# Gate SiLU evacuation in the background projections (`project_rest`), rebuilt from an exponential and a reciprocal

A Trainium2 kernel in Tile, reviewed for correctness before it was run.

## The reference

~~~python
import jax, jax.numpy as jnp
from jax import lax
import numpy as np
D_MODEL = 1024
BATCH = 1
SEQ = 1024
DEPTH = 2
GRID_W = 64
CTX_LEN = 256
HEAD_DIM = 64
ATTN_HEADS = (D_MODEL // 2) // HEAD_DIM
ATTN_KV_HEADS = 2
ATTN_WIDTH = ATTN_HEADS * HEAD_DIM
KV_WIDTH = ATTN_KV_HEADS * HEAD_DIM
Q_BLOCK = 128
ROPE_THETA = 10000.0
HG_DIM = 64
HG_HEADS = (D_MODEL // 4) // HG_DIM
HG_WIDTH = HG_HEADS * HG_DIM
HG_CHUNK = 64
F_MIN = 1e-30
FT_DIM = 64
FT_GROUPS = (D_MODEL // 4) // FT_DIM
FT_WIDTH = FT_GROUPS * FT_DIM
MIX_WIDTH = ATTN_WIDTH + HG_WIDTH + FT_WIDTH
PROJ_WIDTH = ATTN_WIDTH + 2 * KV_WIDTH + 5 * HG_WIDTH + FT_WIDTH
D_FF = 2816
CONV_W = 3
ALPHA = (2 * DEPTH) ** 0.25
BETA = (8 * DEPTH) ** -0.25
EPS = 1e-6
kernel_name = 'hymba_style_hgrn2_fnet_gqa_prefix_dit'
def split_proj(p):
    sizes = [ATTN_WIDTH, KV_WIDTH, KV_WIDTH, HG_WIDTH, HG_WIDTH, HG_WIDTH, HG_WIDTH, HG_WIDTH, FT_WIDTH]
    return jnp.split(p, [int(s) for s in np.cumsum(sizes)[:-1]], axis=-1)
def rms_norm(x, g):
    xf = x.astype(jnp.float32)
    y = xf * lax.rsqrt(jnp.mean(xf * xf, axis=-1, keepdims=True) + EPS)
    return (y * g.astype(jnp.float32)).astype(x.dtype)
def layer_norm(x, g, b):
    xf = x.astype(jnp.float32)
    mu = jnp.mean(xf, axis=-1, keepdims=True)
    var = jnp.mean(jnp.square(xf - mu), axis=-1, keepdims=True)
    y = (xf - mu) * lax.rsqrt(var + EPS)
    return (y * g.astype(jnp.float32) + b.astype(jnp.float32)).astype(x.dtype)
def to_heads(a, n):
    b, t, _ = a.shape
    return a.reshape(b, t, n, -1).transpose(0, 2, 1, 3)
def axial_rope(x, row, col):
    half = x.shape[-1] // 2
    nf = half // 2
    inv = ROPE_THETA ** (-jnp.arange(nf, dtype=jnp.float32) / nf)
    def rotate(xa, pos):
        ang = pos.astype(jnp.float32)[:, None] * inv
        cos = jnp.cos(ang).astype(x.dtype)
        sin = jnp.sin(ang).astype(x.dtype)
        x1, x2 = xa[..., :nf], xa[..., nf:]
        return jnp.concatenate([x1 * cos - x2 * sin, x1 * sin + x2 * cos], axis=-1)
    return jnp.concatenate([rotate(x[..., :half], row), rotate(x[..., half:], col)], axis=-1)
def group_queries(q):
    b, nh, t, hd = q.shape
    return q.reshape(b, ATTN_KV_HEADS, nh // ATTN_KV_HEADS, t, hd)
def attend(q, k, v):
    s = jnp.einsum('bhgqd,bhkd->bhgqk', q, k).astype(jnp.float32) * (HEAD_DIM ** -0.5)
    p = jax.nn.softmax(s, axis=-1).astype(v.dtype)
    return jnp.einsum('bhgqk,bhkd->bhgqd', p, v)
def latent_attention(q, k_all, v_all):
    b, kvh, g, t, hd = q.shape
    nb = t // Q_BLOCK
    qb = jnp.moveaxis(q.reshape(b, kvh, g, nb, Q_BLOCK, hd), 3, 0)
    o = lax.map(lambda qblk: attend(qblk, k_all, v_all), qb)
    return o.transpose(1, 0, 4, 2, 3, 5).reshape(b, t, kvh * g * hd)
def gla_scan(q, k, v, logf, s0, reverse):
    if reverse:
        q, k, v, logf = (jnp.flip(a, axis=2) for a in (q, k, v, logf))
    b, h, t, dk = q.shape
    n = t // HG_CHUNK
    def chunks(a):
        return a.reshape(b, h, n, HG_CHUNK, a.shape[-1]).transpose(2, 0, 1, 3, 4)
    tri = jnp.tril(jnp.ones((HG_CHUNK, HG_CHUNK), dtype=bool))[:, :, None]
    def step(state, inp):
        qc, kc, vc, lf = inp
        cum = jnp.cumsum(lf, axis=2)
        diff = cum[:, :, :, None, :] - cum[:, :, None, :, :]
        decay = jnp.where(tri, jnp.exp(jnp.where(tri, diff, 0.0)), 0.0)
        scores = jnp.einsum('bhtk,bhtsk,bhsk->bhts', qc, decay, kc)
        o = (jnp.einsum('bhts,bhsv->bhtv', scores, vc)
             + jnp.einsum('bhtk,bhkv->bhtv', qc * jnp.exp(cum), state))
        last = cum[:, :, -1, :]
        state = (jnp.exp(last)[..., None] * state
                 + jnp.einsum('bhsk,bhsv->bhkv', kc * jnp.exp(last[:, :, None, :] - cum), vc))
        return state, o
    s_final, o = lax.scan(step, s0, (chunks(q), chunks(k), chunks(v), chunks(logf)))
    o = o.transpose(1, 2, 0, 3, 4).reshape(b, h, t, v.shape[-1])
    if reverse:
        o = jnp.flip(o, axis=2)
    return o, s_final
def hgrn_qv(hq, hi):
    q = to_heads(jax.nn.silu(hq), HG_HEADS).astype(jnp.float32)
    v = to_heads(hi, HG_HEADS).astype(jnp.float32)
    return q, v
def hgrn_forget(hf, lb):
    lbh = lb.reshape(HG_HEADS, 1, HG_DIM)
    z = to_heads(hf, HG_HEADS).astype(jnp.float32)
    f = lbh + (1.0 - lbh) * jax.nn.sigmoid(z)
    logf = jnp.log(jnp.maximum(f, F_MIN))
    return logf, 1.0 - f
def hgrn_out(o, hg, g):
    b, h, t, dv = o.shape
    on = rms_norm(o.transpose(0, 2, 1, 3), g)
    gate = jax.nn.silu(hg.astype(jnp.float32)).reshape(b, t, h, dv)
    return (on * gate).reshape(b, t, h * dv).astype(hg.dtype)
def fourier_mix(u, w):
    b, t, _ = u.shape
    ug = u.reshape(b, t, FT_GROUPS, FT_DIM).astype(jnp.float32)
    z = jnp.fft.fft2(ug, axes=(1, 3), norm='ortho').real.astype(u.dtype)
    return jnp.einsum('btgc,gcd->btgd', z, w).reshape(b, t, FT_WIDTH)
def conv_ffn(h, w_up, conv_w, conv_b, w_down):
    u = h @ w_up
    up = jnp.pad(u, ((0, 0), (1, 1), (0, 0)))
    u = up[:, :-2] * conv_w[0] + up[:, 1:-1] * conv_w[1] + up[:, 2:] * conv_w[2] + conv_b
    a, g = jnp.split(u, 2, axis=-1)
    return (a * jax.nn.silu(g)) @ w_down
def setup_inputs(seed: int = 0) -> dict:
    key = jax.random.key(seed)
    ks = jax.random.split(key, 21)
    f32 = jnp.float32
    def nrm(k, shape, s):
        return jax.random.normal(k, shape, f32) * s
    return {
        'x': nrm(ks[0], (BATCH, SEQ, D_MODEL), 1.0),
        'c': nrm(ks[1], (BATCH, D_MODEL), 1.0),
        'ctx': nrm(ks[2], (BATCH, CTX_LEN, D_MODEL), 1.0),
        'c_ctx': nrm(ks[3], (D_MODEL,), 1.0),
        'w_ada': nrm(ks[4], (DEPTH, D_MODEL, 6 * D_MODEL), 0.5 * D_MODEL ** -0.5),
        'b_ada': nrm(ks[5], (DEPTH, 6 * D_MODEL), 0.02),
        'w_in': nrm(ks[6], (DEPTH, D_MODEL, PROJ_WIDTH), D_MODEL ** -0.5),
        'q_norm': 1.0 + nrm(ks[7], (DEPTH, HEAD_DIM), 0.02),
        'k_norm': 1.0 + nrm(ks[8], (DEPTH, HEAD_DIM), 0.02),
        'hg_lb': nrm(ks[9], (DEPTH, 2, HG_WIDTH), 0.5),
        'hg_norm': 1.0 + nrm(ks[10], (DEPTH, HG_DIM), 0.02),
        'ft_w': nrm(ks[11], (DEPTH, FT_GROUPS, FT_DIM, FT_DIM), FT_DIM ** -0.5),
        'w_out': nrm(ks[12], (DEPTH, MIX_WIDTH, D_MODEL), BETA * MIX_WIDTH ** -0.5),
        'ln1_g': 1.0 + nrm(ks[13], (DEPTH, D_MODEL), 0.02),
        'ln1_b': nrm(ks[14], (DEPTH, D_MODEL), 0.02),
        'w_up': nrm(ks[15], (DEPTH, D_MODEL, 2 * D_FF), D_MODEL ** -0.5),
        'conv_w': nrm(ks[16], (DEPTH, CONV_W, 2 * D_FF), CONV_W ** -0.5),
        'conv_b': nrm(ks[17], (DEPTH, 2 * D_FF), 0.02),
        'w_down': nrm(ks[18], (DEPTH, D_FF, D_MODEL), BETA * D_FF ** -0.5),
        'ln2_g': 1.0 + nrm(ks[19], (DEPTH, D_MODEL), 0.02),
        'ln2_b': nrm(ks[20], (DEPTH, D_MODEL), 0.02),
    }
def reference(x, c, ctx, c_ctx, w_ada, b_ada, w_in, q_norm, k_norm, hg_lb, hg_norm, ft_w, w_out,
              ln1_g, ln1_b, w_up, conv_w, conv_b, w_down, ln2_g, ln2_b):
    b, t, _ = x.shape
    rows = t // GRID_W
    row = jnp.repeat(jnp.arange(rows, dtype=jnp.int32), GRID_W)
    col = jnp.tile(jnp.arange(GRID_W, dtype=jnp.int32), rows)
    lb_soft = jax.nn.softmax(hg_lb.astype(jnp.float32), axis=0)
    lower = jnp.cumsum(lb_soft, axis=0) - lb_soft[:1]
    zero_state = jnp.zeros((b, HG_HEADS, HG_DIM, HG_DIM), jnp.float32)
    for l in range(DEPTH):
        need_ctx = l < DEPTH - 1
        mod = (jax.nn.silu(c) @ w_ada[l] + b_ada[l])[:, None, :]
        sh1, sc1, g1, sh2, sc2, g2 = jnp.split(mod, 6, axis=-1)
        mod_c = jax.nn.silu(c_ctx) @ w_ada[l] + b_ada[l]
        sh1c, sc1c, g1c, sh2c, sc2c, g2c = jnp.split(mod_c, 6, axis=-1)
        h = x * (1 + sc1) + sh1
        hc = ctx * (1 + sc1c) + sh1c
        q, k, v, hq, hi, hff, hfb, hg, ft = split_proj(h @ w_in[l])
        qc, kc, vc, hqc, hic, hffc, hfbc, hgc, ftc = split_proj(hc @ w_in[l])
        kc_h = rms_norm(to_heads(kc, ATTN_KV_HEADS), k_norm[l])
        vc_h = to_heads(vc, ATTN_KV_HEADS)
        q_h = axial_rope(rms_norm(to_heads(q, ATTN_HEADS), q_norm[l]), row, col)
        k_h = axial_rope(rms_norm(to_heads(k, ATTN_KV_HEADS), k_norm[l]), row, col)
        k_all = jnp.concatenate([kc_h, k_h], axis=2)
        v_all = jnp.concatenate([vc_h, to_heads(v, ATTN_KV_HEADS)], axis=2)
        attn = latent_attention(group_queries(q_h), k_all, v_all)
        lb_f, lb_b = lower[l, 0], lower[l, 1]
        qa_c, va_c = hgrn_qv(hqc, hic)
        lfc_f, kfc_f = hgrn_forget(hffc, lb_f)
        lfc_b, kfc_b = hgrn_forget(hfbc, lb_b)
        oc_f, s_f = gla_scan(qa_c, kfc_f, va_c, lfc_f, zero_state, False)
        oc_b, s_b = gla_scan(qa_c, kfc_b, va_c, lfc_b, zero_state, True)
        qa, va = hgrn_qv(hq, hi)
        lf_f, kf_f = hgrn_forget(hff, lb_f)
        lf_b, kf_b = hgrn_forget(hfb, lb_b)
        o_f, _ = gla_scan(qa, kf_f, va, lf_f, s_f, False)
        o_b, _ = gla_scan(qa, kf_b, va, lf_b, s_b, True)
        rec = hgrn_out(o_f + o_b, hg, hg_norm[l])
        four = fourier_mix(ft, ft_w[l])
        mix = jnp.concatenate([attn, rec, four], axis=-1) @ w_out[l]
        x1 = layer_norm(ALPHA * x + g1 * mix, ln1_g[l], ln1_b[l])
        ffn = conv_ffn(x1 * (1 + sc2) + sh2, w_up[l], conv_w[l], conv_b[l], w_down[l])
        x = layer_norm(ALPHA * x1 + g2 * ffn, ln2_g[l], ln2_b[l])
        if need_ctx:
            qc_h = group_queries(rms_norm(to_heads(qc, ATTN_HEADS), q_norm[l]))
            attn_c = attend(qc_h, kc_h, vc_h).transpose(0, 3, 1, 2, 4).reshape(b, ctx.shape[1], ATTN_WIDTH)
            rec_c = hgrn_out(oc_f + oc_b, hgc, hg_norm[l])
            four_c = fourier_mix(ftc, ft_w[l])
            mix_c = jnp.concatenate([attn_c, rec_c, four_c], axis=-1) @ w_out[l]
            ctx1 = layer_norm(ALPHA * ctx + g1c * mix_c, ln1_g[l], ln1_b[l])
            ffn_c = conv_ffn(ctx1 * (1 + sc2c) + sh2c, w_up[l], conv_w[l], conv_b[l], w_down[l])
            ctx = layer_norm(ALPHA * ctx1 + g2c * ffn_c, ln2_g[l], ln2_b[l])
    return x
_drawn_inputs = setup_inputs
def setup_inputs(seed=0):
    import zlib
    import numpy as np
    out = dict(_drawn_inputs(seed))
    spreads = {}
    factors = {'ctx': 8.0,
     'c_ctx': 8.0,
     'b_ada': 5.413,
     'q_norm': 8.0,
     'k_norm': 8.0,
     'hg_lb': 8.0,
     'hg_norm': 30.217,
     'conv_b': 8.0}
    for name, (base, spread) in spreads.items():
        noise = np.random.default_rng([zlib.crc32(name.encode()), seed]).standard_normal(out[name].shape)
        drawn = base * np.exp(spread * noise) if base else spread * noise
        out[name] = __import__('jax').numpy.asarray(drawn.astype(out[name].dtype))
    for name, factor in factors.items():
        out[name] = (out[name] * factor).astype(out[name].dtype)
    return out
~~~

## The kernel before

This version produced NaN or inf:

~~~text
NonfiniteError: dt.float32@pxs_3061_set:[[256, 128], [1, 256]]_acted has 3 nonfinite elements, 0.0091552734375%
~~~

Parts that the change does not touch are left out, as marked.

~~~python
from contextlib import ExitStack, nullcontext
from itertools import chain, product
import numpy as np
import concourse.bass as bass
import concourse.tile as tile
from concourse import mybir
from concourse.masks import make_identity
from concourse._compat import with_exitstack
F32 = mybir.dt.float32
F32R = mybir.dt.float32r
I32 = mybir.dt.int32
AF = mybir.ActivationFunctionType
ALU = mybir.AluOpType
AX = mybir.AxisListType
PSUM = bass.MemoryType.PSUM
P = 128
D = 1024
KD = D // P
SEQ = 1024
CTX = 256
T = CTX + SEQ
NT = T // P
NCT = CTX // P
DEPTH = 2
HD = 64
NH = 8
HG = 4
DFF = 2816
NJ = DFF // P
ALPHA = (2 * DEPTH) ** 0.25
EPS = 1e-6
F_MIN = 1e-30
GRID_W = 64
ROPE_THETA = 10000.0
NLEV = 7
P1_SHARE = 0.45
FT_SHARE = 0.03
HG_SHARE = 0.5
HG_STAGGER = 4.0
P3_FILL = 10.0
EARLY = 6
P_BUFS = {512: 10, 256: 5}
AHEAD = {"qk": 50, "max": 50, "exp": 0, "pt": 0, "split": 0, "pv": 0}
SIDE = {"p1": (0, 0), "ft": (0, 0), "hg": (0, 0)}
C_Q, C_KV, C_HQ, C_HI, C_FF, C_FB, C_HG, C_FT = 0, 512, 768, 1024, 1280, 1536, 1792, 2048
# ... lines 46 to 72 left out
def hybrid_backbone_kernel(ctx: ExitStack, tc: tile.TileContext, A: dict, out: bass.AP):
    nc = tc.nc
    def pool(name, bufs=1, **kw):
        return tc.tile_pool(name=name, bufs=bufs, reuse_waits="tile", **kw)
# ... lines 77 to 85 left out
    ident = const.tile([P, P], F32, name="ident")
    make_identity(nc, ident)
    identr = const.tile([P, P], F32R, name="identr")
    nc.scalar.copy(identr, ident)
    zcol = const.tile([P, KD], F32, name="zcol")
    nc.vector.memset(zcol, 0.0)
    mhalf = const.tile([P, KD], F32, name="mhalf")
# ... lines 93 to 96 left out
    def w_raw(src, shape, rp=None, nraw=2, tag="raw"):
        raw = (rp or wp).tile([P, 1024], F32, tag=tag, bufs=nraw, name="raw")
# ... lines 99 to 101 left out
    def w_split(src, shape, hp=None, tag="", bufs=3, eng=None, rp=None, nraw=2):
        raw, _ = w_raw(src, shape, rp, nraw)
        hp = hp or wp
        hi = hp.tile([P, 1024], F32R, tag="whi" + tag, bufs=bufs, name="whi")
        lo = hp.tile([P, 1024], F32R, tag="wlo" + tag, bufs=bufs, name="wlo")
# ... lines 107 to 122 left out
    BANKS = {"u": (0, 1, 2, 3), "d": (4, 5, 6, 7), "t": (0, 1, 2),
             "p": tuple(range(7)), "g": (7,)}
    taken = dict.fromkeys(BANKS, 0)
    def psu(shape, nm="pu", tag="u"):
        b = BANKS[tag][taken[tag] % len(BANKS[tag])]
        taken[tag] += 1
        t = ps.tile([P, 512], F32, tag=f"b{b}", bufs=1, name=nm)
# ... lines 130 to 135 left out
    def columns(pp, specs, eng=None):
        loaded = []
        for src, n, nm in specs:
            rows = pp.tile([P, P], F32, name=nm + "_rows")
# ... lines 140 to 143 left out
        for rows, n, nm in loaded:
            t = psu([P, P], "pcol", "d")
            nc.tensor.transpose(t[:, 0:n], in_=rows[0:n, :], identity=ident[0:n, 0:n])
            c = const.tile([P, n], F32, name=nm)
# ... lines 148 to 150 left out
    NF = 2 * NJ
    scol = const.tile([P, KD, 32], F32, name="scol")
    lncol, convw, convb, lbs = {}, [], [], []
    def condition_columns(pp):
        *_, cols = columns(pp, [(A["c"].rearrange("a (k p) -> (a k) p", p=P), KD, "ccol"),
                            (A["c_ctx"].rearrange("(k p) -> k p", p=P), KD, "cccol")])
        nc.vector.memset(scol, 0.0)
        nc.scalar.activation(out=scol[:, :, 0], in_=cols["ccol"], func=AF.Silu)
        nc.scalar.activation(out=scol[:, :, 1], in_=cols["cccol"], func=AF.Silu)
    def parameter_columns(pp):
        lns = ("ln1_g", "ln1_b", "ln2_g", "ln2_b")
# ... lines 162 to 173 left out
        lbt = const.tile([P, 8], F32, name="lbt")
        lb = const.tile([P, 4], F32, name="lb")
        omlb = const.tile([P, 4], F32, name="omlb")
        nc.vector.tensor_tensor(out=lb, in0=lbraw[:, 0:4], in1=lbraw[:, 4:8], op=ALU.max)
        for i in range(2):
            nc.vector.tensor_tensor(out=lbt[:, 4 * i:4 * i + 4], in0=lbraw[:, 4 * i:4 * i + 4], in1=lb, op=ALU.subtract)
        nc.scalar.activation(out=lbt, in_=lbt, func=AF.Exp)
        nc.vector.tensor_tensor(out=lb, in0=lbt[:, 0:4], in1=lbt[:, 4:8], op=ALU.add)
        nc.vector.reciprocal(out=lb, in_=lb)
# ... lines 183 to 186 left out
    mod = [const.tile([P, 48, 2], F32, name=f"mod{l}") for l in range(DEPTH)]
    def ada(l, i, u, rp, nraw, tag, bank):
        acc = psu([P, 256], "pada", bank)
        wsrc = A["w_ada"][l].rearrange("k (i g u n) -> i u k g n", i=3, g=4, u=2)
        for k in range(KD):
# ... lines 192 to 195 left out
            if k == 3:
                bias = sm.tile([P, 256], F32, tag="adab", bufs=1, name="adab")
# ... lines 198 to 202 left out
        row = sm.tile([P, 256], F32, tag="adar", bufs=1, name="adar")
# ... lines 204 to 219 left out
    def mod_cols(l, which, ln, s):
        m = mod[l].rearrange("p (w k) s -> p w k s", w=6)
        sh, sc = m[:, 3 * which, :, s], m[:, 3 * which + 1, :, s]
        a = const.tile([P, KD], F32, name=f"ma{l}{which}{s}")
        b = const.tile([P, KD], F32, name=f"mb{l}{which}{s}")
# ... lines 225 to 239 left out
    def put_T(yt, dst, c0, pp, bufs=2, tag="u"):
        for half in range(2):
            t = transposed(yt, half, tag)
            st = pp.tile([P, 4, P], F32, tag="stT", bufs=bufs, name="stT")
# ... lines 244 to 255 left out
    def make_hT(hi, lo, src, c0, n, o0, cols, rp, eng=None):
        for k in range(KD):
            raw = rp.tile([P, 516], F32, tag="evac", bufs=2, name="hraw")
# ... lines 259 to 263 left out
    TILES = list(range(NCT - 1, -1, -1)) + list(range(NT - 1, NCT - 1, -1))
    BLK = [(0, CTX), (CTX, 512), (CTX + 512, 512)]
# ... lines 266 to 269 left out
    def hT_tiles(hp, b):
        n = BLK[b][1]
        return hp.tile([P, KD, n], F32R, name=f"hhi{b}"), hp.tile([P, KD, n], F32R, name=f"hlo{b}")
# ... lines 273 to 301 left out
    def project_ws(ww, hT, dst, blks, acc_tile, st, stages, block_first=False, keep=None):
        wv = {}
        for x, y in product(blks, range(2)) if block_first else product(range(2), blks):
# ... lines 305 to 315 left out
            t = st.tile([P, 512], F32, tag="ev", bufs=2, name="ev")
# ... lines 317 to 320 left out
            else:
                nc.scalar.copy(t[:, 0:n], acc[:, 0:n])
            nc.sync.dma_start(out=dst[cc, :, o:o + n], in_=t[:, 0:n])
            stages.push(None)
            yield 2.5e-3 * n
    def project_qkv(l, ww, hT, st, S, bg, tiles):
        xs_tiles = [i for i in tiles if l == 0 or i >= NCT]
        gq = st.tile([P, 2, HD], F32, name="gq")
        nc.sync.dma_start(out=gq[:, 0, :], in_=A["q_norm"][l, :].partition_broadcast(P))
        nc.sync.dma_start(out=gq[:, 1, :], in_=A["k_norm"][l, :].partition_broadcast(P))
        nc.vector.tensor_scalar(out=gq[:, 1, :], in0=gq[:, 1, :], scalar1=8.0, scalar2=None, op0=ALU.mult)
        def norm_rope(i, acc, nh, gi, tab):
            w = nh * HD
            av = acc.rearrange("p (h c) -> p h c", h=nh)
            sq = st.tile([P, 256], F32, tag="sq", bufs=1, name="sq")
            sv = sq[:, 0:w].rearrange("p (h c) -> p h c", h=nh)
            nc.scalar.activation(out=sv, in_=av, func=AF.Square)
            ss = st.tile([P, 4], F32, tag="ss", bufs=4, name="ss")
            nc.vector.tensor_reduce(out=ss[:, 0:nh], in_=sv, axis=AX.X, op=ALU.add)
            rsqrt(ss[:, 0:nh], ss[:, 0:nh], 64 * EPS)
            qa = st.tile([P, 256], F32, tag="qa", bufs=3, name="qa")
            qav = qa[:, 0:w].rearrange("p (h c) -> p h c", h=nh)
            if i < NCT:
                nc.vector.tensor_tensor(out=qav, in0=av, in1=gq[:, gi, None, :].to_broadcast([P, nh, HD]), op=ALU.mult)
            else:
                x = i - NCT
                qb = st.tile([P, 256], F32, tag="qb", bufs=2, name="qb")
                nc.vector.tensor_tensor(out=qav, in0=av, in1=tab[:, x, 0, None, :].to_broadcast([P, nh, HD]), op=ALU.mult)
                q5 = acc.rearrange("p (h a r f) -> p h a r f", h=nh, a=2, r=2)
                b5 = qb[:, 0:w].rearrange("p (h a r f) -> p h a r f", h=nh, a=2, r=2)
                s5 = tab[:, x, 1, :].rearrange("p (a r f) -> p a r f", a=2, r=2)
                for r in range(2):
                    nc.vector.tensor_tensor(
                        out=b5[:, :, :, r, :], in0=q5[:, :, :, 1 - r, :],
                        in1=s5[:, None, :, r, :].to_broadcast([P, nh, 2, 16]), op=ALU.mult)
                nc.vector.tensor_tensor(out=qa[:, 0:w], in0=qa[:, 0:w], in1=qb[:, 0:w], op=ALU.add)
            yield
            nc.vector.tensor_tensor(out=qav, in0=qav, in1=ss[:, 0:nh, None].to_broadcast([P, nh, HD]), op=ALU.mult)
            return qav
        def rope_table(gi, nm):
            tab = st.tile([P, SEQ // P, 2, HD], F32, tag="ropeg", bufs=2, name=nm)
            nc.sync.dma_start(out=tab[:, :, 0, :], in_=A["k_cos"].rearrange("(i p) c -> p i c", p=P))
            nc.sync.dma_start(out=tab[:, :, 1, :], in_=A["k_sin"].rearrange("(i p) c -> p i c", p=P))
            nc.gpsimd.tensor_tensor(
                out=tab[:, :, 0, :], in0=tab[:, :, 0, :],
                in1=gq[:, gi, None, :].to_broadcast([P, SEQ // P, HD]), op=ALU.mult)
            gv = gq[:, gi, :].rearrange("p (a r f) -> p a r f", a=2, r=2)
            tv = tab.rearrange("p i w (a r f) -> p i w a r f", a=2, r=2)
            for r in range(2):
                nc.gpsimd.tensor_tensor(
                    out=tv[:, :, 1, :, r, :], in0=tv[:, :, 1, :, r, :],
                    in1=gv[:, None, :, 1 - r, :].to_broadcast([P, SEQ // P, 2, 16]), op=ALU.mult)
            return tab
        KT, V = S["KT"], S["V"]
        ktab, qtab = rope_table(1, "ktab"), rope_table(0, "qtab")
        def started(g):
            next(g)
            return g
        def use_kv(i, acc):
            vv = acc[:, 128:256].rearrange("p (h c) -> p h c", h=2)
            nc.scalar.copy(V[:, i, :, 0, :], vv)
            nc.scalar.copy(V[:, i, :, 2, :], vv)
            nc.vector.tensor_tensor(out=V[:, i, :, 1, :], in0=vv, in1=f32(V[:, i, :, 0, :]), op=ALU.subtract)
            kr = yield from norm_rope(i, acc[:, 0:128], 2, 1, ktab)
            k3 = st.tile([P, 2, 3, HD], F32R, tag="k3", bufs=4, name="k3")
            nc.scalar.copy(k3[:, :, 0, :], kr)
            nc.vector.tensor_tensor(out=k3[:, :, 1, :], in0=kr, in1=f32(k3[:, :, 0, :]), op=ALU.subtract)
            nc.scalar.copy(k3[:, :, 2, :], kr)
            yield
            t = psu([P, 4, P], "pkt", "d")
            for h in range(2):
                for w in range(2):
                    nc.tensor.transpose(t[:, 2 * h + w, :].bitcast(F32R),
                                        in_=k3[:, h, w:w + 2, :].rearrange("p a c -> p (a c)"), identity=identr)
            nc.vector.tensor_copy(KT[:, :, i * P:(i + 1) * P], t)
        def use_q(half, i, acc):
            qr = yield from norm_rope(i, acc, 4, 0, qtab)
            s2 = st.tile([P, 4, 2, HD], F32R, tag="s2", bufs=4, name="s2")
            nc.scalar.copy(s2[:, :, 0, :], qr)
            nc.gpsimd.tensor_tensor(out=s2[:, :, 1, :], in0=qr, in1=f32(s2[:, :, 0, :]), op=ALU.subtract)
            yield
            t = psu([P, 4, P], "pqt", "d")
            for h in range(4):
                nc.tensor.transpose(t[:, h, :].bitcast(F32R), in_=s2[:, h, :, :].rearrange("p a c -> p (a c)"),
                                    identity=identr)
            qt = st.tile([P, 4, P], F32R, tag="qt", bufs=2, name="qt")
            nc.scalar.copy(qt, t)
            nc.sync.dma_start(out=S["QT"][i][:, 4 * half:4 * half + 4, :], in_=f32(qt))
        def forget(d):
            def keep(t, acc, cc):
                nc.scalar.activation(out=t, in_=acc, func=AF.Sigmoid)
                if l > 0:
                    lb, omlb = lbs
                    x = 2 * d + cc
                    nc.vector.tensor_scalar(out=t, in0=t, scalar1=omlb[:, x:x + 1], scalar2=lb[:, x:x + 1],
                                            op0=ALU.mult, op1=ALU.add)
                nc.vector.tensor_scalar(out=t, in0=t, scalar1=F_MIN, scalar2=None, op0=ALU.max)
            return keep
        def silu(t, acc, cc):
            nc.scalar.activation(out=t, in_=acc, func=AF.Sigmoid)
            nc.vector.tensor_tensor(out=t, in0=t, in1=acc, op=ALU.mult)
        stages = Stages()
        ws = lambda name, blks, keep: project_ws(ww, hT, S[name], blks, psu, st, stages, False, keep)
        xs = lambda use, tl: project_xs(ww, hT, lambda i, acc: started(use(i, acc)), tl, psu, stages)
        if l > 0:
            for _ in project_ws(ww, hT, S["hq"], (2, 1), psu, st, stages, True, silu):
                next(bg, None)
        for part in (xs(use_kv, tiles), xs(lambda i, acc: use_q(0, i, acc), xs_tiles),
                     xs(lambda i, acc: use_q(1, i, acc), xs_tiles), ws("sf", (0, 1, 2), forget(0)),
                     ws("sb", (0, 1, 2), forget(1))) + (() if l else (ws("hq", (0, 1, 2), silu),)):
            for _ in part:
                next(bg, None)
        stages.flush()
    def project_rest(l, ww, hT, st, S, psn):
        xs_tiles = range(NT) if l == 0 else range(NCT, NT)
        stages = Stages()
        def acc_tile(shape, nm):
            return psn.tile(shape, F32, tag="g", bufs=2, name=nm)
        def keep(dst, silu):
            def use(i, acc):
                t = st.tile([P, 512], F32, tag="ev", bufs=2, name="ev")[:, 0:256]
                if silu:
                    nc.scalar.activation(out=t, in_=acc, func=AF.Exp, scale=-1.0)
                    nc.vector.tensor_scalar(out=t, in0=t, scalar1=1.0, scalar2=None, op0=ALU.add)
                    nc.vector.reciprocal(out=t, in_=t)
                    nc.vector.tensor_tensor(out=t, in0=t, in1=acc, op=ALU.mult)
                else:
                    nc.scalar.copy(t, acc)
                nc.sync.dma_start(out=dst[i], in_=t)
            return use
        ws = lambda name, blks: project_ws(ww, hT, S[name], blks, acc_tile, st, stages)
        xs = lambda name, tiles: project_xs(ww, hT, keep(S[name], name == "gate"), tiles, acc_tile, stages)
        yield from xs("gate", xs_tiles)
        yield from xs("hv", range(NT))
        yield from ws("ft", (0, 1, 2) if l == 0 else (1, 2))
    def attention(l, S, ap, psn, finished):
        KT, V = S["KT"], S["V"]
        units = [(i, pr) for i in TILES if l == 0 or i >= NCT for pr in range(NH // 2)]
        state = {}
        def keys(i):
            return NCT if i < NCT else NT
        def score(i, pr):
            nk = keys(i)
            segs = [(s, min(512, nk * P - s)) for s in range(0, nk * P, 512)]
            ns = len(segs)
            if pr == 0:
                qt = ap.tile([P, NH, P], F32R, tag="qt", bufs=1, name="qt")
                nc.gpsimd.dma_start(out=qt, in_=S["QT"][i])
                su = ap.tile([P, NH, 3], F32, tag="su", bufs=2, name="su")
                state["q", i] = qt, su
            qt, su = state["q", i]
            kv = pr // 2
            ps2 = []
            for h in (2 * pr, 2 * pr + 1):
                mx = ap.tile([P, 4], F32, tag="mx", bufs=4, name="mx")
                sc, p = [], []
                for j, (s0, n) in enumerate(segs):
                    t = psn.tile([P, 512], F32, tag="s", bufs=3, name="ps_s")
                    with ahead("qk"):
                        nc.tensor.matmul(t[:, 0:n], lhsT=qt[:, h, :], rhs=KT[:, 2 * kv + 1, s0:s0 + n], start=True, stop=False)
                        nc.tensor.matmul(t[:, 0:n], lhsT=qt[:, h, :], rhs=KT[:, 2 * kv, s0:s0 + n], start=False, stop=True)
                    with ahead("max"):
                        nc.vector.tensor_reduce(out=mx[:, j:j + 1], in_=t[:, 0:n], axis=AX.X, op=ALU.max)
                    sc.append(t)
                with ahead("max"):
                    nc.vector.tensor_reduce(out=mx[:, 3:4], in_=mx[:, 0:ns], axis=AX.X, op=ALU.max, negate=True)
                for j, (s0, n) in enumerate(segs):
                    t = ap.tile([P, n], F32, tag=f"p{n}", bufs=P_BUFS[n], name="p")
                    with ahead("exp"):
                        nc.scalar.activation(out=t, in_=sc[j][:, 0:n], func=AF.Exp, bias=mx[:, 3:4],
                                             accum_out=su[:, h, j:j + 1])
                    p += [t[:, c:c + P] for c in range(0, n, P)]
                ps2.append(p)
                yield 0.84e-3 * nk * P
            state["p", i, pr] = ps2
            if pr == NH // 2 - 1:
                rs = ap.tile([P, NH], F32, tag="rs", bufs=2, name="rs")
                nc.vector.tensor_reduce(out=rs, in_=su[:, :, 0:ns], axis=AX.X, op=ALU.add)
                nc.vector.reciprocal(out=rs, in_=rs)
                t = psn.tile([P, 512], F32, tag="g", bufs=2, name="ps_rs")
                nc.tensor.transpose(t[0:NH, 0:P], in_=rs, identity=ident)
                rt = ap.tile([NH, P], F32, tag="rst", bufs=2, name="rst")
                nc.vector.tensor_copy(rt, t[0:NH, 0:P])
                nc.sync.dma_start(out=S["rs"][:, i * P:(i + 1) * P], in_=rt)
        def value(i, pr):
            nk = keys(i)
            kv = pr // 2
            ps2 = state.pop(("p", i, pr))
            o = psn.tile([P, 256], F32, tag="o", bufs=1, name="ps_o")
            for s2 in range(nk // 2):
                t = psn.tile([P, 2, 2, P], F32, tag="pt", bufs=2, name="ps_t")
                with ahead("pt"):
                    for ss in range(2):
                        for h in range(2):
                            nc.tensor.transpose(t[:, ss, h, :], in_=ps2[h][2 * s2 + ss], identity=ident)
                ph = ap.tile([P, 2, 256], F32R, tag="ph", bufs=2, name="ph")
                pl = ap.tile([P, 2, 256], F32R, tag="pl", bufs=2, name="pl")
                tv = t.rearrange("p s h n -> p s (h n)")
                with ahead("split"):
                    nc.scalar.copy(ph, tv)
                    nc.vector.tensor_tensor(out=pl, in0=tv, in1=f32(ph), op=ALU.subtract)
                with ahead("pv"):
                    for ss in range(2):
                        s = 2 * s2 + ss
                        nc.tensor.matmul(o, lhsT=V[:, s, kv, 1:3, :].rearrange("p a c -> p (a c)"), rhs=pl[:, ss, :],
                                         start=(s == 0), stop=False)
                        nc.tensor.matmul(o, lhsT=V[:, s, kv, 0:2, :].rearrange("p a c -> p (a c)"), rhs=ph[:, ss, :],
                                         start=False, stop=(s == nk - 1))
                yield 0.88
            oa = ap.tile([HD, 256], F32, tag="oa", bufs=1, name="oa")
            ob = ap.tile([HD, 256], F32, tag="ob", bufs=2, name="ob")
            nc.scalar.copy(oa, o[64:128, :])
            nc.vector.tensor_tensor(out=ob, in0=o[0:64, :], in1=oa, op=ALU.add)
            nc.sync.dma_start(
                out=S["mixA"][pr * P:(pr + 1) * P, i * P:(i + 1) * P].rearrange("(h v) n -> v h n", v=HD),
                in_=ob.rearrange("p (h n) -> p h n", h=2))
            if pr == NH // 2 - 1:
                finished.append(i)
        yield from score(*units[0])
        for n, u in enumerate(units):
            gens = [value(*u)] + ([score(*units[n + 1])] if n + 1 < len(units) else [])
            lens = [keys(u[0]) // 2, 2]
            done = [0, 0]
            live = [True] * len(gens)
            while any(live):
                k = min((k for k in range(len(gens)) if live[k]), key=lambda k: ((done[k] + 0.5) / lens[k], -k))
                c = next(gens[k], None)
                if c is None:
                    live[k] = False
                    done[k] = 1e9
                else:
                    done[k] += 1
                    yield c
    def groups(n, gen):
        for _ in gen:
            for _ in range(n - 1):
                next(gen, None)
            yield
    def interleave(main, side, main_total, side_total, ranks):
        def step(gen, rank):
            with tc.high_priority(offset=rank) if rank else nullcontext():
                return next(gen, None)
        m = sd = 0.0
        while True:
            c = step(side, ranks[1])
# ... lines 566 to 573 left out
    def fourier(l, S, fp, psn, stream):
# ... lines 575 to 577 left out
        def pg(shape, name):
            return psn.tile(shape, F32, tag="g", bufs=2, name=name)
        cd = fp.tile([P, 2, P], F32, tag="cd", bufs=1, name="cd")
        nc.sync.dma_start(out=cd[:, 0, :], in_=A["k_cd"])
        nc.sync.dma_start(out=cd[:, 1, :], in_=A["k_sd"])
        wd = fp.tile([P, 2, P], F32, tag="wd", bufs=1, name="wd")
# ... lines 584 to 587 left out
        cw = fp.tile([P, 2, 2, P], F32, tag="cw", bufs=1, name="cw")
# ... lines 589 to 593 left out
        alt = fp.tile([1, 512], F32, tag="alt", bufs=1, name="alt")
# ... lines 595 to 597 left out
        at = fp.tile([P, 4, 2, 256], F32, tag="at", bufs=1, name="at")
        nyq = fp.tile([1, 256], F32, tag="nyq", bufs=1, name="nyq")
        altc = fp.tile([P, 2, 4], F32, tag="altc", bufs=1, name="altc")
        res = fp.tile([P, 2, SEQ], F32, tag="res", bufs=1, name="res")
        for i in range(2):
            f = fp.tile([P, SEQ], F32, tag="f", bufs=2, name="f")
            nc.sync.dma_start(out=f[:, 0:n], in_=S["ft"][i, :, off:off + n])
            fe = fp.tile([P, 516], F32, tag="fe", bufs=1, name="fe")
            fo = fp.tile([P, 516], F32, tag="fo", bufs=1, name="fo")
# ... lines 607 to 632 left out
        for e, c in ((0, "ct"), (1, "st")):
            tb = fp.tile([P, 4, 512], F32, tag=c, bufs=1, name=c)
            nc.sync.dma_start(out=tb[:, 0:nk, 0:h], in_=A[f"k_{c}_{nm}"].rearrange("(k p) n -> p k n", p=P))
            tabs.append(tb)
        for i in range(2):
# ... lines 638 to 641 left out
            qs = fp.tile([P, 512], F32, tag="qs", bufs=1, name="qs")
# ... lines 643 to 655 left out
    def recurrence(l, S, gp2, gp, psum):
        def pg(shape, name):
            if psum[0] is ps:
                return psu(shape, name)
            return psum[0].tile(shape, F32, tag="g", bufs=2, name=name)
        mask = gp.tile([P, 5, 32], I32, name="mask")
        nc.sync.dma_start(out=mask, in_=A["k_mask"])
        ghg = gp2.tile([P, HD], F32, name="ghg")
        nc.sync.dma_start(out=ghg, in_=A["hg_norm"][l, :].partition_broadcast(P))
        nc.vector.tensor_scalar(out=ghg, in0=ghg, scalar1=8.0, scalar2=None, op0=ALU.mult)
        a2all = gp2.tile([P, 2, T], F32, name="a2all")
        opart = gp2.tile([P, NT, 256], F32, name="opart")
        ub = gp2.tile([P, NT, 2, HD], F32, name="ub")
        totb = gp2.tile([P, NT, 2], F32, name="totb")
        stz = [[gp2.tile([P, 2, P], F32, name=f"st{d}{b}") for b in range(2)] for d in range(2)]
# ... lines 671 to 695 left out
        def load_gates(b):
            o, n = BLK[b]
            sgc = gp.tile([P, 2, 2, 512], F32, tag="sig", bufs=1, name="sig")
            qc = gp.tile([P, 2, 512], F32, tag="q", bufs=1, name="q") if l == 0 or b > 0 else None
# ... lines 700 to 704 left out
        def pair_steps(i):
# ... lines 706 to 709 left out
            vt = gp.tile([P, 2, 256], F32, tag="vt", bufs=2, name="vt")
            nc.sync.dma_start(out=vt, in_=S["hv"][i:i + 2].rearrange("i p c -> p i c"))
            q = qc[:, :, o:o + 2 * P] if need_o else None
            W = gp.tile([P, 4, 2, 2 * P], F32, tag="W", bufs=2, name="W")
            nc.vector.tensor_scalar(out=W[:, 2:4], in0=sg, scalar1=-1.0, scalar2=1.0, op0=ALU.mult, op1=ALU.add)
            tv = sg.rearrange("p d c (b r) -> p d c b r", r=2)
            if need_o:
                kc = gp.tile([P, 2, 2 * P], F32, tag="kc", bufs=2, name="kc")
# ... lines 718 to 720 left out
                at = gp.tile([P, 2, 2, 2, P], F32, tag="at", bufs=2, name="at")
                near, next_ = (gp.tile([P, 2, 2, 2, 32], F32, tag=t, bufs=2, name=t) for t in ("near", "next"))
# ... lines 723 to 726 left out
            for v in range(NLEV):
# ... lines 728 to 730 left out
                if need_o:
                    if h < 32:
                        kc = gp.tile([P, 2, 2 * P], F32, tag="kc", bufs=2, name="kc")
# ... lines 734 to 742 left out
                    def across(p, c, o):
                        o ^= h
                        return W[p, 0 if o & h else 1, c, o:o + h]
                    ts = scores(keys, max(h, 32), within if h < 32 else across)
                    for e, t in enumerate(ts):
                        if h < 32:
# ... lines 749 to 767 left out
                tot = gp.tile([P, 2, 2, P], F32, tag="tot", bufs=3, name="tot")
# ... lines 769 to 774 left out
            for x in range(2):
# ... lines 776 to 780 left out
                kt = gp.tile([P, 4, P], F32, tag="kt", bufs=1, name="kt")
# ... lines 782 to 823 left out
        def back_head(i):
            gt = None
            if l == 0 or i >= NCT:
                gt = gp2.tile([P, 256], F32, tag="gt", bufs=3, name="gt")
# ... lines 828 to 837 left out
            if gt is not None:
                ov = opart[:, i, :].rearrange("p (h c) -> p h c", h=HG)
                sq = gp2.tile([P, HG, HD], F32, tag="sq", bufs=2, name="sq")
                nc.scalar.activation(out=sq, in_=ov, func=AF.Square)
                ss = gp2.tile([P, HG], F32, tag="ss", bufs=2, name="ss")
                nc.vector.tensor_reduce(out=ss, in_=sq, axis=AX.X, op=ALU.add)
# ... lines 844 to 856 left out
    def bcast_row(pp, src, nm, tag, scale=None):
        t = pp.tile([P, D], F32, tag=tag, bufs=1, name=nm)
        nc.sync.dma_start(out=t, in_=src.partition_broadcast(P))
        if scale is not None:
            nc.scalar.mul(t, t, scale)
        return t
    def post_half(pp, r, acc, half, g, bufs=2):
        sl = slice(half * 512, half * 512 + 512)
        tmp = pp.tile([P, 512], F32, tag="tmp", bufs=bufs, name="tmp")
        nc.vector.tensor_tensor(out=tmp, in0=acc, in1=g[:, sl], op=ALU.mult)
        nc.vector.tensor_tensor(out=r[:, sl], in0=r[:, sl], in1=tmp, op=ALU.add)
    def load_resid(pp, src, ga, ba, bufs=4, after=None, engs=None):
        r = pp.tile([P, D], F32, tag="r", bufs=bufs, name="r")
# ... lines 870 to 884 left out
    def normalise_steps(pp, r, bn=None, after=None):
        if bn is None:
            bn = pp.tile([P, 2, 6], F32, tag="bn", bufs=3, name="bn")
            for half in range(2):
                nc.vector.bn_stats(out=bn[:, half, :], in_=r[:, half * 512:half * 512 + 512])
        mv = pp.tile([P, 2], F32, tag="mv", bufs=3, name="mv")
        nc.vector.bn_aggr(out=mv, in_=bn.rearrange("p a b -> p (a b)"))
        rstd = pp.tile([P, 1], F32, tag="rstd", bufs=3, name="rstd")
        rsqrt(rstd, mv[:, 1:2], EPS)
        yield
        nb = pp.tile([P, 1], F32, tag="nb", bufs=3, name="nb")
        if after is not None:
            nc.scalar.copy(nb, after())
        nc.vector.tensor_scalar(out=nb, in0=mv[:, 0:1], scalar1=rstd, scalar2=-1.0, op0=ALU.mult, op1=ALU.mult)
        nc.scalar.activation(out=r, in_=r, func=AF.Identity, scale=rstd, bias=nb)
    def out_tile(l, i, S, pa, late, wo, src, y1, yT):
        cs = slice(i * P, (i + 1) * P)
# ... lines 902 to 905 left out
        mr = pa.tile([P, 6, P], F32, tag="mr", bufs=2, name="mr")
        nc.sync.dma_start(out=mr[:, 4:6, :], in_=S["mixF"][:, cs].rearrange("(k p) n -> p k n", p=P))
        nc.sync.dma_start(out=mr[:, 0:4, :], in_=S["mixA"][:, cs].rearrange("(k p) n -> p k n", p=P))
        rb = pa.tile([P, 4, P], F32, tag="rb", bufs=1, name="rb")
# ... lines 910 to 913 left out
        mh = pa.tile([P, KD, P], F32R, tag="mh", bufs=2, name="mh")
        ml = pa.tile([P, KD, P], F32R, tag="ml", bufs=2, name="ml")
# ... lines 916 to 933 left out
    def ffn_in(blk, hp, yT, cols):
        s, off, slen, t0, n = blk
        hi = hp.tile([P, KD, n + 2], F32R, name="h2h")
        lo = hp.tile([P, KD, n + 2], F32R, name="h2l")
# ... lines 938 to 964 left out
    def conv(l, j, part, o, u):
        n = o.shape[-1]
        c = part * NJ + j
        nc.scalar.activation(out=o, in_=u[:, 1:1 + n], func=AF.Identity,
                             scale=convw[l][1][:, c:c + 1], bias=convb[l][:, c:c + 1])
        for tap in (0, 2):
            nc.vector.scalar_tensor_tensor(out=o, in0=u[:, tap:tap + n], scalar=convw[l][tap][:, c:c + 1], in1=o,
                                           op0=ALU.mult, op1=ALU.add)
    def ffn_up(l, blk, fp, h, w, deferred):
        n = blk[4]
        actr = fp.tile([P, NJ, n], F32, tag="actr", bufs=1, name="actr")
        for j in range(NJ):
            cv = []
            for part in range(2):
                cv.append(fp.tile([P, n], F32, tag=f"cv{part}", bufs=2, name=f"cv{part}"))
                conv(l, j, part, cv[part], up_products(l, blk, h, j, part, w))
                if deferred and j > 1:
                    deferred.pop(0)()
            nc.scalar.activation(out=cv[1], in_=cv[1], func=AF.Silu)
            nc.vector.tensor_tensor(out=actr[:, j, :], in0=cv[0], in1=cv[1], op=ALU.mult)
        return actr
    HALF = SEQ // 2
    def h_pair(hp, nm):
        return tuple(hp.tile([P, 4, HALF], F32R, name=nm + x) for x in "hl")
    def load_quarter(rp, yT, t0, k, cols, tag, bufs, eng=None):
        r = rp.tile([P, HALF], F32, tag=tag, bufs=bufs, name="hraw")
        nc.sync.dma_start(out=r, in_=yT[k * P:(k + 1) * P, CTX + t0:CTX + t0 + HALF])
        a, b = (c[:, k:k + 1] for c in cols)
        if eng is nc.scalar:
            nc.scalar.activation(out=r, in_=r, func=AF.Identity, scale=a, bias=b)
        else:
            nc.vector.tensor_scalar(out=r, in0=r, scalar1=a, scalar2=b, op0=ALU.mult, op1=ALU.add)
# ... lines 997 to 1006 left out
    def combined_halves(h, rp, yT, cols):
        for k in range(4):
# ... lines 1009 to 1011 left out
            t1, t2, t3, t4 = (rp.tile([P, HALF], F32, tag=f"t{x}", bufs=1, name="hcomb") for x in range(4))
# ... lines 1013 to 1024 left out
    def up_early(l, j, h, rp, tag, parked):
        w = w_split(w_up_cols(l, 0, j), (KD, P), eng=nc.vector if j < 3 else None)
        p1, c11 = (rp.tile([P, HALF], F32, tag=tag, bufs=2, name="early") for _ in range(2))
# ... lines 1028 to 1032 left out
    ORDER = (("A11", "B11"), ("A12", "B21"), ("S1", "T1"), ("S2", "T2"), ("S3", "T3"), ("A22", "T4"), ("S4", "B22"))
    def up_weights(l, fp):
# ... lines 1035 to 1040 left out
        def operand(j, nm):
            if nm[0] == "A":
                return quarter(j, nm)
            if (j, nm) not in made:
                for o, x, y, op in (("S1", "A21", "A22", ALU.add), ("S2", "S1", "A11", ALU.subtract),
                                    ("S3", "A11", "A21", ALU.subtract), ("S4", "A12", "S2", ALU.subtract)):
                    t = fp.tile([P, 4, P], F32, tag=o, bufs=1, name=o)
# ... lines 1048 to 1050 left out
        def splits(todo):
            for n, (j, nm) in enumerate(todo):
                if n % 2 == 0:
                    own = n // 2 % 5 > 2
                    pair = [(fp if own else wp).tile([P, 1024], F32R, tag=t + "x" * own, bufs=2 if own else 3, name=t)
# ... lines 1056 to 1063 left out
    def up_all(l, fp, todo, ws, h, parked, act, bg):
        U = [fp.tile([P, SEQ + 2], F32, name=f"U{part}") for part in range(2)]
# ... lines 1066 to 1072 left out
        def gate(j):
            for t0 in (HALF, 0):
                cv = []
                for part in (1, 0):
                    o = fp.tile([P, HALF], F32, tag=f"cv{part}", bufs=2, name=f"cv{part}")
                    conv(l, j, part, o, U[part][:, t0:t0 + HALF + 2])
                    if part:
                        nc.scalar.activation(out=o, in_=o, func=AF.Silu)
                    cv.append(o)
                nc.vector.tensor_tensor(out=cv[1], in0=cv[1], in1=cv[0], op=ALU.mult)
# ... lines 1083 to 1111 left out
    NK = NJ // 2
    DOWN = (("P1", "A11", "B11"), ("P7", "S3", "T3"), ("P6", "S2", "T2"), ("P4", "A22", "T4"), ("P5", "S1", "T1"),
            ("P2", "A12", "B21"), ("P3", "S4", "B22"))
    STEPS = [(0,)] + [(k, k + 1) for k in range(1, NK, 2)]
    def down_operands(l, f1, f2, f3, act):
        X, Y = {}, {}
        count = [0, 0]
        def load_w(fw, q, ks):
            count[0] += 1
            t = (fw if count[0] % 2 else wp).tile([P, 1024], F32, tag="raw", bufs=2, name="raw")[:, 0:512 * len(ks)]
# ... lines 1122 to 1125 left out
        def load_a(q, ks, eng=None):
            t = f1.tile([P, 1024], F32, tag="araw", bufs=3, name="araw")[:, 0:512 * len(ks)]
# ... lines 1128 to 1131 left out
        def hold(held, nm, n, size):
            held[n] = (f3[0] if nm == "X" else f2[0]).tile([P, size], F32, tag=f"{nm}{n}", bufs=1, name=nm)
# ... lines 1134 to 1157 left out
        def split(pool_a, tag, bufs, src, eng):
            hi, lo = (pool_a.tile([P, 1024], F32R, tag=t + tag, bufs=bufs, name=t)[:, 0:src.shape[-1]] for t in ("whi", "wlo"))
# ... lines 1160 to 1167 left out
    def down_all(l, fp, fa, ops, ready, y1, rows, finish, deferred, halfway):
        split_a, split_w = ops
        p1, v, u = ([fa.tile([P, 512], F32, name=f"{t}{m}") for m in range(4)] for t in ("p1", "v", "u"))
# ... lines 1171 to 1173 left out
        def load_r(i, after):
            ga, ba, _ = rows()
            rs[i] = load_resid(fp, y1[i], ga, ba, 6, after=after, engs=(nc.vector, nc.gpsimd))
            bns[i] = fp.tile([P, 2, 6], F32, tag="bn", bufs=6, name="bn")
        def post(i, cs, eng, direct=False):
            for half, c in enumerate(cs):
                if c is not None:
                    sl = slice(half * 512, half * 512 + 512)
                    o = c
                    if direct:
                        o = fp.tile([P, 512], F32, tag="tmp", bufs=2, name="tmp")
# ... lines 1185 to 1188 left out
        def combine(p, m, c):
# ... lines 1190 to 1197 left out
            elif p == "P4":
                t = fp.tile([P, 512], F32, tag="tmp", bufs=2, name="tmp")
# ... lines 1200 to 1216 left out
        LOADS = [(NCT + 4 + m, ("P1", m + 2)) for m in range(4)] + [
# ... lines 1218 to 1256 left out
    def ffn_down(l, blk, fp, fx, act, w, y1, rows, finish):
# ... lines 1258 to 1262 left out
        bns = [fp.tile([P, 2, 6], F32, tag="bn", bufs=6, name="bn") for _ in range(nt)]
        for half in range(2):
            accs = [psu([P, 512], "pd", "d") for _ in range(nt)]
            tail = []
            for j2 in range(NJ // 2):
                wd = w(A["w_down"][l, j2 * 256:(j2 + 1) * 256, half * 512:half * 512 + 512].rearrange(
                    "(k p) c -> p k c", p=P), (2, 512))
                for jj in range(2):
                    j = 2 * j2 + jj
                    ah = fx.tile([P, n], F32R, tag="ah", bufs=na, name="ah")
                    al = fx.tile([P, n], F32R, tag="al", bufs=na, name="al")
# ... lines 1274 to 1296 left out
    def first_tiles(hT, mcols, pp):
        for i in range(NT):
            xt = pp.tile([P, D], F32, tag="araw", bufs=4, name="xt")
# ... lines 1300 to 1302 left out
            raw = pp.tile([P, D], F32, tag="araw", bufs=4, name="hraw").rearrange("p (k n) -> p k n", k=KD)
            for half in range(2):
                t = transposed(xt, half)
                for q in range(4):
                    k = 4 * half + q
                    v = t[:, q * P:(q + 1) * P]
                    if half:
                        nc.scalar.activation(out=raw[:, k, :], in_=v, func=AF.Identity, scale=a[:, k:k + 1], bias=c[:, k:k + 1])
                    else:
                        nc.vector.tensor_scalar(out=raw[:, k, :], in0=v, scalar1=a[:, k:k + 1], scalar2=c[:, k:k + 1],
# ... lines 1313 to 1327 left out
    for l in range(DEPTH):
        last = l == DEPTH - 1
        streams = (0, 1) if l == 0 else (0,)
        S = {
# ... lines 1332 to 1345 left out
        S["KT"] = kvp.tile([P, 4, T], F32R, name="KT")
        S["V"] = kvp.tile([P, NT, 2, 3, HD], F32R, name="V")
# ... lines 1348 to 1530 left out
_INS = ["x", "c", "ctx", "c_ctx", "w_ada", "b_ada", "w_in", "q_norm", "k_norm", "hg_lb", "hg_norm", "ft_w", "w_out",
        "ln1_g", "ln1_b", "w_up", "conv_w", "conv_b", "w_down", "ln2_g", "ln2_b"]
def kernel(**inputs):
# ... lines 1534 to 1537 left out
    for name, a in [(n, np.ascontiguousarray(inputs[n])) for n in _INS] + list(shape_constants().items()):
        arrays[f"in_{name}_dram"] = a
        args[name] = nc.dram_tensor(f"in_{name}_dram", a.shape, mybir.dt.from_np(a.dtype), kind="ExternalInput").ap()
    o = nc.dram_tensor("out_0_dram", (1, SEQ, D), F32, kind="ExternalOutput").ap()
# ... lines 1542 to 1546 left out
~~~

## The change

The gate columns are projected while attention runs, so their SiLU is formed from Exp, the function the softmax already uses, as `acc / (1 + exp(-acc))`. The pre-activation is first bounded below at -80 on the Vector engine while leaving PSUM, so the exponential stays inside fp32. The Scalar engine then exponentiates in place in SBUF, and the add, reciprocal and final product with the original `acc` follow as before. Below -80 the SiLU is zero for all practical purposes, so the bound should not alter the result.

~~~diff
--- before.py
+++ after.py
@@ -439,9 +439,10 @@
         def keep(dst, silu):
             def use(i, acc):
                 t = st.tile([P, 512], F32, tag="ev", bufs=2, name="ev")[:, 0:256]
                 if silu:
-                    nc.scalar.activation(out=t, in_=acc, func=AF.Exp, scale=-1.0)
+                    nc.vector.tensor_scalar(out=t, in0=acc, scalar1=-80.0, scalar2=None, op0=ALU.max)
+                    nc.scalar.activation(out=t, in_=t, func=AF.Exp, scale=-1.0)
                     nc.vector.tensor_scalar(out=t, in0=t, scalar1=1.0, scalar2=None, op0=ALU.add)
                     nc.vector.reciprocal(out=t, in_=t)
                     nc.vector.tensor_tensor(out=t, in0=t, in1=acc, op=ALU.mult)
                 else:
~~~

## The check

The check is the build for the chip, then a run in the instruction-level simulator with its race detector on. The run must end, and the outputs must be finite and agree with the reference within bounds. The ways it can end:

A. it passes
B. a data race: two accesses to the same memory (SBUF, PSUM or DRAM) that nothing orders, a PSUM bank conflict among them
C. a semaphore race: a wait that different increments can meet, or an increment or clear that is not ordered with a wait and can change what the wait sees
D. deadlock or hang: instructions wait on each other for ever, whether the build finds the cycle, the simulator stops, or the run times out
E. NaN or inf turns up in an output or on the way
F. wrong values: finite, but they differ from the reference by more than the check allows
G. a read of memory that was never written or still holds another tile's data, or an access out of bounds
H. the build refuses the kernel: no space, an operand or instruction that the hardware rules do not allow, or a check of the builder such as low-precision accumulation
I. the chip stops the program with an error

## The review, before the run

**Is this the place that failed?** The failing tensor is a `pxs` accumulator viewed as `[[256, 128], [1, 256]]`. In `project_rest`, `acc_tile` allocates the requested shape directly. `psu` instead allocates `[P, 512]`, which would give a row step of 512. The only non-copy activation on a `project_rest` accumulator is the gate's Exp, and three elements of 32768 is the reported 0.00916 %.

The magnitudes agree. `ctx` has spread 8 and `c_ctx` is also scaled by 8, so `sc1c` has a spread near 2.8 and `hc` near 24. `w_in` preserves variance, so gate pre-activations also spread near 24. fp32 exp overflows above 88.7, about 3.7 sigma, which predicts a few elements per context tile.

**Numerics after the change.**
- The Exp input is at least -80, so its output is at most e^80 = 5.5e34, below 3.4e38.
- Adding 1 keeps it finite. The reciprocal is 1.8e-35, still a normal number.
- The product uses the unclamped `acc`: about -100 × 1.8e-35 = -1.8e-33. The true value is smaller still, so the difference is invisible.
- For large positive `acc`, exp(-acc) goes to 0 and the result is `acc`.
- Any error in the Exp table is relative and passes smoothly through `1/(1+e)`.

**Ordering on `t` and `acc`.** `t` is now first written by the Vector engine, then read and written in place by the Scalar engine, then by three Vector operations, then read by `nc.sync.dma_start(out=dst[i], in_=t)`. Every access names a tile, so Tile orders the chain. `acc` now has two Vector readers, the clamp and the last product. The bank was already held until that product, so its release point does not move. The Scalar engine no longer reads this PSUM bank on the gate path.

**Slots.** Tag `ev` has two slots and `g` has two. The clamp of trip n needs the slot freed by the DMA of trip n-2. That DMA depends on the product of trip n-2, which depends on nothing later. Moving the first write to another engine adds no cycle, and the order of first writes within the tag is unchanged.

**Legality.** `tensor_scalar` with `scalar2=None, op0=ALU.max` already appears in `forget`. A PSUM `in0` to `tensor_scalar` appears in `first_tiles`. The last `tensor_tensor` has one PSUM input (`acc`) and one SBUF input (`t`), within the single-PSUM-input limit of the Trainium skill's PSUM page. All operands are fp32 `[128, 256]`, and `t` is fully written before it is read.

**Other sources of NaN or inf.**
- The attention Exp has bias `mx[:, 3:4]`, the negated row maximum over all segments, so its argument is at most about zero. The row sum is at least about 1 before `reciprocal`.
- `su[:, :, 0:ns]` and `mx[:, 0:ns]` read only columns written for that tile; ns is 1 or 3.
- The lower-bound softmax subtracts the maximum before its Exp.
- `silu` for `hq` and `forget` use Sigmoid, which cannot overflow; the forget value is floored at `F_MIN`.
- The visible recurrence uses `1 - f` and gate values. Underflow of products to zero matches the reference's exp of a large negative number.
- The condition and FFN gates use `AF.Silu` directly.
- In layer 1 the gate covers latent tiles only, with much smaller values.

**Wrong values.** Scores reach a few hundred because `q_norm` and `k_norm` are scaled by 8. QK contracts both hi/lo halves against both KT arrangements, so all four cross products are kept. PV keeps the hi·hi, hi·lo and lo·hi terms at least. The edit does not touch this.

**Least trust:** code that runs after the former stop, chiefly the omitted recurrence and FFN lines. The earlier run ended before their values could be compared under these scaled inputs. Nothing visible there points to a fault.

Chances: A 86 %, B 1 %, C 1 %, D 1 %, E 4 %, F 5 %, G 1 %, H 1 %, I 0 %.

Forecast: A.

## The result

The version passed the check.

## Why

The two runs differ only by the clamp in `project_rest`. Without it the run stopped with "3 nonfinite elements, 0.0091552734375%". With it the check passed. That pair decides that the clamp removed the non-finite values and that the rest of the program stayed within its bounds.

**Where the overflow was.** Three elements are that percentage of 32768, which is a `[128, 256]` tile. The printed row step of 256 fits `acc_tile`, which passes `shape` through, while `psu` allocates `[P, 512]`. In `project_rest` the only activation on an accumulator that can turn a finite number into inf was `func=AF.Exp, scale=-1.0`.

The inputs make this likely. SiLU of a `c_ctx` of spread 8 has rms near 5.7, and `w_ada` brings `sc1c` to about 2.8. `hc` is then near 24, and `w_in` keeps that size. The fp32 limit at 88.7 lies about 3.7 deviations out, so about four of 32768 elements cross it.

**Why the bound holds.** `scalar1=-80.0 ... op0=ALU.max` keeps the Exp result at or below 5.5e34, against a limit of 3.4e38. The reciprocal is then at least 1.8e-35, a normal number. For `acc` near -100 the product is about -1.8e-33, where the true SiLU is smaller still. A bound of -89 would let about 4.5e38 overflow again. A bound of -10 would leave about -1e-3 at `acc` = -24 in place of about -1e-9. `ALU.min` would leave the inputs below -88.7 to overflow as before and drive the other gates to about zero. None of these was run.

**Why the product is still right.** The clamp writes `t`, not `acc`. The last line, `in0=t, in1=acc`, therefore reads the original value, and positive inputs pass through the clamp unchanged.

**Ordering.** Vector writes `t`, Scalar rewrites it in place, Vector performs three more operations, and the DMA reads it. Each step names the same tile, so Tile places the waits. The bank of `acc` was already held until the product, so its release does not move. Tags `ev` and `g` keep two slots each and the same order of first writes. Beyond its place in the Vector queue, the new instruction waits for its own accumulator and for an older user of its slot, and the passing run shows that no cycle arose.

**Operands.** `tensor_scalar` takes one PSUM input, as `first_tiles` already does if `transposed`, whose body is left out, returns a PSUM tile. The final `tensor_tensor` has one input in PSUM and one in SBUF.

**What the evidence does not settle.** The body of `project_xs` is left out, so the link from `pxs` to the gate rests on the tile shape and on the success of the change. The message names one tensor. How many later tiles would also have overflowed is not shown. The margin by which the outputs met the bounds is not shown either.

## On a chip

The Trainium skill's page "ScalarE: Activation LUTs" gives Exp errors measured on [1,2) and computed from the tables over [-10,10]; the gate uses Exp at arguments up to 80, for which the page shows no measured or computed error, only the table generator's budget of 400 ULP. A relative error there would be harmless, because the result is near zero, but a chip run is needed to confirm it (not run). Speed is also open, since the gate path gained one Vector instruction per tile.

## The review in hindsight

The forecast was right. The deciding step was tying the message to one instruction: 3 of 32768 elements, a row step of 256 rather than 512, and "The only non-copy activation on a `project_rest` accumulator is the gate's Exp". The spread estimate of 24 then explained why a few elements overflowed, and e^80 = 5.5e34 showed that the clamp leaves ample room.

It also checked that the final product uses the unclamped `acc`, and followed both ends of the chain, the reciprocal as well as the exponential.

One statement is weaker than the code allows: "PV keeps the hi·hi, hi·lo and lo·hi terms at least". `V` holds hi, lo, hi in its three places. The slices `1:3` against `pl` and `0:2` against `ph`, with the two output halves added into `ob`, give all four products. This did not affect the forecast.

## What to carry to other kernels

When SiLU or sigmoid is rebuilt from Exp and a reciprocal, estimate the spread of the pre-activation from the input scales and compare its tail with 88.7, the fp32 overflow point of exp. A clamp before Exp must keep both the exponential and its reciprocal in range, and, where the final product reads the unclamped value, the reciprocal at the bound times the most negative input must be negligible. Use the count and shape in a non-finite message to narrow the search: here 3 of 32768 elements and a row step of 256 pointed to the accumulators of `project_rest`, where one activation could overflow.
